# A change to a kernel

A Trainium2 kernel in Tile. Each change is traced through the code before it is run; then its result is given, and at the end why.

## The inputs

From the reference program:

~~~python
D_MODEL = 1024
BATCH = 1
SEQ = 2048
DEPTH = 1
CHUNK = 64
EPS = 1e-6
HEAD_DV = 64
MIX_W = D_MODEL
RET_W = MIX_W // 4
GLA_W = MIX_W // 4
HG_W = MIX_W - RET_W - GLA_W
RET_HEADS = RET_W // HEAD_DV
HG_HEADS = HG_W // HEAD_DV
GLA_HEADS = GLA_W // HEAD_DV
RET_DK = 64
HG_DK = 64
GLA_DK = HEAD_DV // 2
RET_KW = RET_HEADS * RET_DK
HG_FD = HG_HEADS * HG_DK
GLA_KW = GLA_HEADS * GLA_DK
GLA_RANK = 16
GLA_GATE_NORM = 16.0
ROPE_BASE = 10000.0
D_FF = 256 * ((8 * D_MODEL // 3 + 255) // 256)
CONV_W = 3
IN_SIZES = (RET_KW, RET_KW, RET_W, RET_W,
            HG_FD, HG_FD, HG_W, HG_W,
            GLA_KW, GLA_KW, GLA_W, GLA_W, GLA_RANK)
N_IN = sum(IN_SIZES)
kernel_name = "hybrid_ret_hgrn2_gla_convffn_adaln"
_drawn_inputs = setup_inputs
def setup_inputs(seed: int = 0) -> dict:
    key = jax.random.key(seed)
    ks = jax.random.split(key, 15)
    f32 = jnp.float32
    def nrm(k, shape, s):
        return jax.random.normal(k, shape, f32) * s
    return {
        "x": nrm(ks[0], (BATCH, SEQ, D_MODEL), 1.0),
        "c": nrm(ks[1], (BATCH, D_MODEL), 1.0),
        "w_in": nrm(ks[2], (DEPTH, D_MODEL, N_IN), D_MODEL ** -0.5),
        "w_gla_up": nrm(ks[3], (DEPTH, GLA_RANK, GLA_KW), GLA_RANK ** -0.5),
        "b_gla": nrm(ks[4], (DEPTH, GLA_KW), 0.01),
        "lb_logits": nrm(ks[5], (DEPTH, HG_FD), 0.5),
        "head_gain": 1.0 + nrm(ks[6], (DEPTH, MIX_W), 0.02),
        "w_out": nrm(ks[7], (DEPTH, MIX_W, D_MODEL), MIX_W ** -0.5),
        "w_ada": nrm(ks[8], (DEPTH, D_MODEL, 6 * D_MODEL), 0.5 * D_MODEL ** -0.5),
        "b_ada": nrm(ks[9], (DEPTH, 6 * D_MODEL), 0.01),
        "w_up": nrm(ks[10], (DEPTH, D_MODEL, 2 * D_FF), D_MODEL ** -0.5),
        "conv_w": nrm(ks[11], (DEPTH, CONV_W, 2 * D_FF), CONV_W ** -0.5),
        "conv_b": nrm(ks[12], (DEPTH, 2 * D_FF), 0.01),
        "w_down": nrm(ks[13], (DEPTH, D_FF, D_MODEL), D_FF ** -0.5),
        "final_gain": 1.0 + nrm(ks[14], (D_MODEL,), 0.02),
    }
def setup_inputs(seed=0):
    import zlib
    import numpy as np
    out = dict(_drawn_inputs(seed))
    spreads = {}
    factors = {'b_gla': 25.135,
     'head_gain': 71.122,
     'b_ada': 4.607,
     'conv_b': 106.994,
     'final_gain': 22.307}
    for name, (base, spread) in spreads.items():
        noise = np.random.default_rng([zlib.crc32(name.encode()), seed]).standard_normal(out[name].shape)
        drawn = base * np.exp(spread * noise) if base else spread * noise
        out[name] = __import__('jax').numpy.asarray(drawn.astype(out[name].dtype))
    for name, factor in factors.items():
        out[name] = (out[name] * factor).astype(out[name].dtype)
    return out
~~~

## The kernel

This version passes the check below. Parts that the changes do not touch are left out, as marked.

~~~python
import heapq
import math
from contextlib import ExitStack
import concourse.bass as bass
import concourse.tile as tile
from concourse import mybir
from concourse._compat import with_exitstack
F32 = mybir.dt.float32
F32R = mybir.dt.float32r
I32 = mybir.dt.int32
U32 = mybir.dt.uint32
AF = mybir.ActivationFunctionType
ALU = mybir.AluOpType
PSUM = bass.MemoryType.PSUM
P = 128
D = 1024
SEQ = 2048
KD = D // P
TB = 512
NB = SEQ // TB
NCH = TB // P
NCHUNK = SEQ // P
NS = NCH + 1
NTE, NTL = 6, 2
# ... lines 25 to 29 left out
SB = 2 * TB
ORDER = [("h", 0), ("g", 0), ("h", 1), ("h", 2), ("h", 3), ("r", 0), ("r", 1)]
KTILES = [t for kind, u in ORDER for t in {"h": [2 + u], "g": [6, 7], "r": [u]}[kind]]
# ... lines 33 to 36 left out
NRAW = 2
# ... lines 38 to 42 left out
class Clock:
    def __init__(self):
        self.t, self.n, self.due, self.line, self.busy = 0.0, 0, [], [], False
    def at(self, us, fn):
# ... lines 47 to 49 left out
        t, _, fn = heapq.heappop(self.due)
        self.t = max(self.t, t)
        fn()
    def adv(self, us):
        self.t += us
        while self.due and self.due[0][0] <= self.t:
            self._next()
    def until(self, done):
        while not done():
            self._next()
    def chain(self, gen, us):
        def step():
            for gap in gen:
                if gap is None:
                    self.busy = False
                    self._start()
                else:
                    self.at(gap, step)
                    return
        self.line.append((self.t + us, step))
        self._start()
    def _start(self):
        if not self.busy and self.line:
            self.busy = True
            t, step = self.line.pop(0)
            self.at(max(0.0, t - self.t), step)
@with_exitstack
def trunk(ctx, tc, xT, vecs, cvec, cst, rope, msk, wada, win, walow, wgla, wout, wup, wdown, out):
# ... lines 78 to 84 left out
    pt = sb("tmp", 1)
    px = sb("x", 1)
    mix = ctx.enter_context(ExitStack())
    pu = mix.enter_context(tc.tile_pool(name="unit", bufs=2))
    p1 = mix.enter_context(tc.tile_pool(name="const1", bufs=1))
    pp = ctx.enter_context(tc.tile_pool(name="ps", bufs=1, space=PSUM))
# ... lines 91 to 99 left out
    def tmp(name, shape=(P, 512)):
        return pt.tile(list(shape), F32, tag="te", name=name, bufs=NTE)
# ... lines 102 to 105 left out
    V, S, G, T = nc.vector, nc.scalar, nc.gpsimd, nc.tensor
# ... lines 107 to 116 left out
    def newton(x, y, n):
        V.tensor_scalar(y[:].bitcast(I32), x[:].bitcast(I32), -0.5, MAGIC, op0=ALU.mult, op1=ALU.add)
        a = small("nw", n)
        for _ in range(3):
            V.scalar_tensor_tensor(a[:], y[:], -0.5, y[:], op0=ALU.mult, op1=ALU.mult)
            V.tensor_tensor(a[:], a[:], x[:], op=ALU.mult)
            V.scalar_tensor_tensor(y[:], a[:], 1.5, y[:], op0=ALU.add, op1=ALU.mult)
# ... lines 124 to 133 left out
    V.tensor_scalar(oml[:], lb[:], -1.0, 1.0, op0=ALU.mult, op1=ALU.add)
# ... lines 135 to 137 left out
    S.activation(c_act[:], craw[:], AF.Sigmoid)
# ... lines 139 to 141 left out
    for g in (1, 4):
        V.tensor_scalar(bada1[:, 8 * g:8 * g + 8], bada1[:, 8 * g:8 * g + 8], 1.0, None, op0=ALU.add)
    def ada_load(m, early):
        if early:
            raw = pa.tile([P, D], F32, tag="a4k", name=f"wada{m}")
        else:
            raw = pw.tile([P, D], F32, tag="wraw", name=f"wada{m}", bufs=NRAW)
        nc.sync.dma_start(raw[:], wada[m])
        return raw
    def ada(m, raw=None):
        if raw is None:
            raw = ada_load(m, False)
        V.tensor_tensor_reduce(raw[:], raw[:], c_act[:], 1.0, bada1[:, m:m + 1], op0=ALU.mult, op1=ALU.add,
# ... lines 155 to 161 left out
    def ada_next():
        m = later.pop(0) if later else None
        if m is not None:
            ada(m)
    def piece(src, name, key, both=False, ahead=50):
        ada_next()
        with tc.high_priority(offset=ahead):
            hi = pw.tile([P, 1024], F32R, tag="whi", name="h" + name)
            lo = pw.tile([P, 1024], F32R, tag="wlo", name="l" + name)
            if key + "h" in kept:
                nc.sync.dma_start(hi[:].bitcast(F32), kept[key + "h"][:])
                nc.sync.dma_start(lo[:].bitcast(F32), kept[key + "l"][:])
                return hi, lo
            raw = pw.tile([P, 1024], F32, tag="wraw", name="r" + name, bufs=NRAW)
            nc.sync.dma_start(raw[:], src)
            S.copy(hi[:], raw[:])
            if key + "l" in kept:
                nc.sync.dma_start(lo[:].bitcast(F32), kept[key + "l"][:])
            else:
                V.tensor_tensor(lo[:], raw[:], hi[:], op=ALU.subtract)
                if both:
                    keep(key + "h", hi[:])
                keep(key + "l", lo[:])
        return hi, lo
    def split3(ps, lhs, rhs, first, last, more=False):
        T.matmul(ps, lhs[0], rhs[0], start=first, stop=False, skip_group_check=more)
        T.matmul(ps, lhs[0], rhs[1], start=False, stop=False, skip_group_check=more)
        T.matmul(ps, lhs[1], rhs[0], start=False, stop=last, skip_group_check=more)
    h = [None] * KD
    HALVES = [slice(0, TB // 2), slice(TB // 2, TB)]
    ready = {}
    def cf_gemm(name, i, parts=(slice(0, TB),)):
        if name in ready:
            return ready.pop(name)
        hi, lo = piece(win[i], name, f"i{i}")
        ps = acc_ps("ps" + name)
        for ts in parts:
            for k in range(KD):
                sl = slice(k * P, (k + 1) * P)
                split3(ps[:, ts], (hi[:, sl], lo[:, sl]), (h[k][:, 0, ts], h[k][:, 1, ts]), k == 0, k == KD - 1)
                adv(3 * M512)
        return ps
    def tf_gemm(name, i):
        if name in ready:
            return ready.pop(name)
        pss = [acc_ps(f"ps{name}_{j}") for j in range(NCH // 2)]
        for half in range(2):
            hi, lo = piece(win[i + half], f"{name}_{half}", f"i{i + half}")
            for c in range(NCH):
                o = pss[c // 2][:, (c % 2) * 256:(c % 2) * 256 + 256]
                for kk in range(4):
                    k = half * 4 + kk
                    sl = slice(kk * 256, (kk + 1) * 256)
                    cs = slice(c * P, (c + 1) * P)
                    split3(o, (h[k][:, 0, cs], h[k][:, 1, cs]), (hi[:, sl], lo[:, sl]),
                           k == 0 and c % 2 == 0, k == KD - 1 and c % 2 == 1)
# ... lines 218 to 228 stand in the diff
                nc.sync.dma_start(raw[:], src)
                hi = pw.tile([P, 2, 512], F32R, tag="whi", name=f"h{name}_{q4}")
                lo = pw.tile([P, 2, 512], F32R, tag="wlo", name=f"l{name}_{q4}")
                S.copy(hi[:], raw[:])
                key = f"t{i}_{q4}l"
                flat = lo[:].rearrange("p a n -> p (a n)")
                if key in kept:
                    nc.sync.dma_start(flat.bitcast(F32), kept[key][:])
                else:
                    V.tensor_tensor(lo[:], raw[:], hi[:], op=ALU.subtract)
                    keep(key, flat)
            for c in range(NCH):
                cs = slice(c * P, (c + 1) * P)
                for kk in range(2):
                    k = half * 4 + sub * 2 + kk
                    sl = slice(kk * 256, (kk + 1) * 256)
                    split3(pss[c][:].rearrange("p (a n) -> p a n", a=2), (h[k][:, 0, cs], h[k][:, 1, cs]),
                           (hi[:, :, sl], lo[:, :, sl]), k == 0, k == KD - 1)
                    adv(3 * M512)
        return pss
    def rstd(acc, name, bc, then, bank=None, gap=4.5):
        bank = bank or late_ps
        def first():
# ... lines 252 to 255 left out
            with tc.high_priority(offset=CHAIN):
                V.tensor_scalar(x[:], p[:, 0:NCH], 1.0 / D, EPS, op0=ALU.mult, op1=ALU.add)
                newton(x, r, NCH)
            clock.at(gap, lambda: second(r))
        def second(r):
# ... lines 261 to 263 left out
            S.copy(bc, p[:])
            then()
        return first
    def sumsq(acc, x, k, name, sl=slice(0, TB), first=None):
        if k == 0 if first is None else first:
            S.activation(acc[:, sl], x[:, sl], AF.Square)
        else:
            sq = late(f"sq{name}{k}")
            S.activation(sq[:, sl], x[:, sl], AF.Square)
            V.tensor_tensor(acc[:, sl], acc[:, sl], sq[:, sl], op=ALU.add)
# ... lines 274 to 280 left out
    def low(t, k):
        V.scalar_tensor_tensor(h[k][:, 1, :], t, SH1[:, k:k + 1], h[k][:, 0, :], op0=ALU.add, op1=ALU.subtract)
    xs = {}
    bc1 = {}
    done = set()
# ... lines 286 to 292 left out
    def startup():
        x, W, pending = [], {}, []
        for k in range(KD):
            x.append(x_tile(f"x0_{k}", k))
            nc.sync.dma_start(x[k], xT[0, :, k, :])
        raws = {}
        def weight(name, i, extra=False):
            raw = pw.tile([P, 1024], F32, tag="wraw", name="r" + name, bufs=NRAW)
            nc.sync.dma_start(raw[:], win[i])
            if extra:
                t = [pa.tile([P, 1024], F32R, tag="a4k", name=n + name) for n in "hl"]
            else:
                t = [pw.tile([P, 1024], F32R, tag="w" + n, name=n[0] + name) for n in ("hi", "lo")]
            W[name] = [*t, raw, i]
        def cast(name):
            S.copy(W[name][0][:], W[name][2][:])
        def low_part(name):
            hi, lo, raw, i = W[name]
            V.tensor_tensor(lo[:], raw[:], hi[:], op=ALU.subtract)
        def cond(m):
            ada(m, raws.pop(m))
# ... lines 314 to 325 left out
        ps = late_ps("ssn1_0")
# ... lines 327 to 329 left out
        V.tensor_scalar(ms[:], ps[:, 0:NCH], 1.0 / D, EPS, op0=ALU.mult, op1=ALU.add)
# ... lines 331 to 333 left out
        ps = late_ps("bcn1_0")
# ... lines 335 to 338 left out
        S.copy(bc[:], ps[:])
# ... lines 340 to 342 left out
        def put(kind, k, w):
            two = (0, 1) if w == 0 else (0,)
            if kind in "fq":
                sl = slice(k * P, (k + 1) * P)
                for p in two:
                    T.matmul((pf if kind == "f" else pq)[:], W[kind][w][:, sl], h[k][:, p, :],
                             start=k == 0 and w == 0 and p == 0, stop=k == KD - 1 and w == 1, skip_group_check=True)
            else:
                sl = slice((k % 4) * 256, (k % 4 + 1) * 256)
# ... lines 352 to 364 left out
        parts = {"f", "q"}, set()
        for k, (ld, first, then, wl) in enumerate(plan):
# ... lines 367 to 375 left out
            if k in (1, 4):
                name = "v0" if k == 1 else "v1"
                cast(name)
                parts[0].add(name)
            for m in then:
                cond(m)
            low(x[k], k)
            if wl:
                low_part(wl)
                parts[1].add(wl)
            pending += [(kind, k, w) for w in (0, 1) for kind in "fqv"]
# ... lines 387 to 390 left out
    def norm1_stat(b):
        acc = new_acc(f"n1_{b}")
        for k in range(KD):
            x = tmp(f"x{b}_{k}")
# ... lines 395 to 397 left out
        clock.at(22.0, rstd(acc, f"n1_{b}", bc1[b][:], lambda: done.add(("n1", b)), gap=8.0))
    def norm1_h(b):
        clock.until(lambda: ("n1", b) in done)
        for k in range(KD):
            t = tmp(f"xn{b}_{k}")
# ... lines 403 to 406 left out
    def new_qbd(name, rows):
        q = p1.tile([P, 2, TB], F32, tag="qbd", name="qb" + name, bufs=3)
        for hh in range(2):
            G.memset(q[64 * hh:64 * hh + 64, 1 - hh, :], 0.0)
            if rows[hh][1] - rows[hh][0] < 64:
                G.memset(q[64 * hh:64 * hh + 64, hh, :], 0.0)
        return q
    states = [p1.tile([P, NS, P], F32, tag=f"S{i}", name=f"S{i}") for i in range(7)]
# ... lines 415 to 437 stand in the diff
        S.activation(sq[:], o[:].rearrange("p c e -> p (c e)"), AF.Square)
        ms = small("oms" + name)
        V.tensor_reduce(ms[:], sq[:].rearrange("p (a e) -> p a e", e=64), axis=mybir.AxisListType.X, op=ALU.add)
        V.tensor_scalar(ms[:], ms[:], 1.0 / 64, EPS, op0=ALU.mult, op1=ALU.add)
        rs = small("ors" + name)
        newton(ms, rs, 8)
        V.tensor_tensor(o8, o8, rs[:].unsqueeze(2).to_broadcast([P, 8, 64]), op=ALU.mult)
        V.tensor_tensor(o[:], o[:], sg[:], op=ALU.mult)
    def transposed(b, pos, o, name):
        ps = late_ps("oT" + name)
# ... lines 448 to 450 left out
        g = vec[:, V_HG + pos:V_HG + pos + 1]
        S.activation(oT[:, 0, :], ps[:], AF.Copy, scale=g)
        V.scalar_tensor_tensor(oT[:, 1, :], ps[:], g, oT[:, 0, :], op0=ALU.mult, op1=ALU.subtract)
        oTs[b][pos] = oT
    def attn_out(name, b, attn, v, qn, Sst):
        ps = late_ps("o" + name)
# ... lines 457 to 467 left out
    def decays(f, e):
        cur, tree = f[:], []
        for s in LEVELS:
            ev = cur.rearrange("p (n t) -> p n t", t=2)
            tree.append(ev)
# ... lines 473 to 476 left out
    def gated(name, b, ui, pos, kq, decay, subs, qk, sel):
        Sst = states[ui]
        tree, cur = decay
        two = len(subs) > 1
        attns = []
        for i, _ in enumerate(subs):
            at = pa.tile([P, 8 * P], F32, tag="a4k", name=f"at{name}_{i}")
            G.memset(at[:], 0.0)
            attns.append(at)
        nh = 2 * len(subs)
        ps = late_ps("dt" + name)
        for c in range(NCH):
            T.matmul(ps[:, c * nh:(c + 1) * nh], qk[:, c * P:(c + 1) * P], sel, start=True, stop=True)
        dots = pu.tile([P, NCH * nh], F32, tag="dots", name="dot" + name, bufs=3)
        S.copy(dots[:], ps[:, 0:NCH * nh])
        adv(4 * MF)
# ... lines 493 to 499 stand in the diff
                    T.matmul(ps[:, c * P:(c + 1) * P].rearrange("p (h n s) -> p h n s", h=2, s=s),
                             kq[:, c * P:(c + 1) * P], rhs, start=True, stop=True)
                pss.append(ps)
# ... lines 503 to 509 stand in the diff
                V.tensor_tensor(kv, kv, ev[:, :, 1:2].to_broadcast([P, nn, s]), op=ALU.mult)
                for ps, at in zip(pss, attns):
                    dst = at[:].rearrange("p (a n t s) -> p a n t s", a=8, t=2, s=s)[:, :, :, 1, :]
                    src = ps[:].rearrange("p (a n s) -> p a n s", a=8, s=s)
                    if s >= 32:
                        for j0 in range(0, P, 2 * s):
                            S.copy(dst[j0:j0 + s, :, j0 // (2 * s), :], src[j0:j0 + s, :, j0 // (2 * s), :])
                    else:
                        mk = m_all[:, li * 64:li * 64 + 64].rearrange("p (n s) -> p n s", s=s)
# ... lines 519 to 536 stand in the diff
            with tc.high_priority(offset=CHAIN):
                for c in range(NCH):
                    for hh, (r0, r1) in enumerate(rows):
                        es = slice(64 * hh, 64 * hh + 64)
                        dst = Sst[r0:r1, (b * NCH + c + 1) % NS, es]
                        u = ps[r0:r1, c * P + hh * 64:c * P + hh * 64 + 64]
                        if b == 0 and c == 0:
                            V.tensor_copy(dst, u)
                        elif c < NCH - 1 or b < NB - 1:
                            V.scalar_tensor_tensor(dst, Sst[r0:r1, (b * NCH + c) % NS, es], cur[r0:r1, c:c + 1], u,
                                                   op0=ALU.mult, op1=ALU.add)
# ... lines 548 to 554 stand in the diff
            dd = dots[:].rearrange("p (c h) -> p c h", h=nh)[:, :, 2 * i:2 * i + 2]
            o4 = o[:].rearrange("p c (h e) -> p c h e", e=64)
            with tc.high_priority(offset=CHAIN):
                V.tensor_tensor(o4, v[:].rearrange("p c (h e) -> p c h e", e=64),
                                dd.unsqueeze(3).to_broadcast([P, NCH, 2, 64]), op=ALU.mult)
            ps = attn_out(f"{name}_{i}", b, at, v, q[:, 0, :], Sst)
            adv(12 * MF)
            with tc.high_priority(offset=CHAIN):
                V.tensor_tensor(o[:].rearrange("p c e -> p (c e)"), o[:].rearrange("p c e -> p (c e)"), ps[:],
                                op=ALU.add)
                post(o, sg, f"{name}_{i}")
            os.append(o)
        yield None
        for i, o in enumerate(os):
# ... lines 569 to 575 stand in the diff
        e = pu.tile([P, TB], F32, tag="e", name="e" + nm)
        ps = cf_gemm("hf" + nm, 4 * u + 1)
        sf, sn = tmp("sf" + nm), tmp("sn" + nm)
        S.activation(sf[:], ps[:], AF.Sigmoid)
        S.activation(sn[:], ps[:], AF.Sigmoid, scale=-1.0)
        V.tensor_scalar(f[:], sf[:], oml[:, u:u + 1], lb[:, u:u + 1], op0=ALU.mult, op1=ALU.add)
        V.tensor_scalar(kq[:], sn[:], oml[:, u:u + 1], None, op0=ALU.mult)
        ps = cf_gemm("hq" + nm, 4 * u)
        sq = tmp("sq" + nm)
        S.activation(sq[:], ps[:], AF.Sigmoid)
        V.tensor_tensor(sq[:], ps[:], sq[:], op=ALU.mult)
        qk = tmp("qk" + nm)
        V.tensor_tensor(qk[:], sq[:], kq[:], op=ALU.mult)
        rows = [(0, 64), (64, 128)]
        q = new_qbd(nm, rows)
        V.tensor_tensor(sq[:], sq[:], f[:], op=ALU.mult)
        for hh, (r0, r1) in enumerate(rows):
            S.copy(q[r0:r1, hh, :], sq[r0:r1, :])
# ... lines 594 to 600 stand in the diff
        raw = pt.tile([P, KD, 16], F32, tag="te", name="alraw", bufs=NTE)
        nc.sync.dma_start(raw[:], walow)
        S.copy(alow[:, :, 0:16], raw[:])
        V.tensor_tensor(alow[:, :, 16:32], raw[:], alow[:, :, 0:16], op=ALU.subtract)
        nc.sync.dma_start(gup[0:16, :], wgla)
        nc.sync.dma_start(gup[16:32, :], wgla)
    def unit_g(b, pos):
        nm = f"g{b}"
        kq = pu.tile([P, TB], F32, tag="k", name="k" + nm, bufs=3)
        f = pu.tile([P, TB], F32, tag="f", name="f" + nm, bufs=3)
        e = pu.tile([P, TB], F32, tag="e", name="e" + nm)
        ps = acc_ps("al" + nm)
# ... lines 613 to 616 left out
        al = tmp("al" + nm, (32, TB))
        S.copy(al[:], ps[0:32, :])
        ps = cf_gemm("ak" + nm, 17)
        S.mul(kq[:], ps[:], 32.0 ** -0.5)
        ps = cf_gemm("aq" + nm, 16)
        qs = tmp("q" + nm)
        S.copy(qs[:], ps[:])
        ps = early_ps("z" + nm)
        T.matmul(ps[:], gup[:], al[:], start=True, stop=True)
        adv(4 * M512)
        z, t = tmp("z" + nm), tmp("zt" + nm)
# ... lines 628 to 633 left out
        qk = tmp("qk" + nm)
        V.tensor_tensor(qk[:], qs[:], kq[:], op=ALU.mult)
        V.tensor_tensor(qs[:], qs[:], f[:], op=ALU.mult)
        decay = decays(f, e)
        subs = []
        for i in range(2):
            rows = [(32 * i, 32 * i + 32), (64 + 32 * i, 96 + 32 * i)]
            q = new_qbd(f"{nm}_{i}", rows)
            for hh, (r0, r1) in enumerate(rows):
                S.copy(q[r0:r1, hh, :], qs[r0:r1, :])
# ... lines 644 to 651 stand in the diff
        if r == 0:
            rots[b] = pu.tile([P, NCH, 2, 32], F32, tag="rope", name="rope" + nm, bufs=1)
            nc.sync.dma_start(rots[b][:], rope[b])
        cos, sin = (rots[b][:, :, i, :] for i in range(2))
        kk = pu.tile([P, NCH, P], F32, tag="kk", name="kk" + nm)
        kc = pu.tile([P, TB], F32, tag="k", name="kc" + nm, bufs=3)
        q = new_qbd(nm, [(0, 64), (64, 128)])
        vsg = tok_tiles(nm)
        pss = tf512("qkvg" + nm, 22 + 4 * r)
        a, bb = ([tmp(f"{n}{i}{nm}") for i in range(2)] for n in ("ra", "rb"))
# ... lines 662 to 668 stand in the diff
            x4 = x[:].rearrange("p (c g t n) -> p c g t n", c=NCH, t=2, n=32)
            y4 = y[:].rearrange("p (c g t n) -> p c g t n", c=NCH, t=2, n=32)
            V.tensor_tensor(y4[:, :, :, 0, :], x4[:, :, :, 1, :], s4, op=ALU.mult)
            V.tensor_tensor(y4[:, :, :, 1, :], x4[:, :, :, 0, :], s4, op=ALU.mult)
            V.tensor_tensor(x8, x8, cos.unsqueeze(2).to_broadcast([P, NCH, 4, 32]), op=ALU.mult)
            V.tensor_tensor(x4[:, :, :, 0, :], x4[:, :, :, 0, :], y4[:, :, :, 0, :], op=ALU.subtract)
            V.tensor_tensor(x4[:, :, :, 1, :], x4[:, :, :, 1, :], y4[:, :, :, 1, :], op=ALU.add)
        kd = c_all[:, C_KD + 2 * r:C_KD + 2 * r + 2]
        V.tensor_tensor(kk[:].rearrange("p c (h n) -> p c h n", n=64),
                        a[1][:].rearrange("p (c h n) -> p c h n", c=NCH, n=64),
# ... lines 679 to 685 stand in the diff
        for c in range(NCH):
            T.transpose(qps[:, c * P:(c + 1) * P], a[:, c * P:(c + 1) * P], ident)
        for c in range(NCH):
            T.transpose(kps[:, c * P:(c + 1) * P], kk[:, c, :], ident)
        qn = pu.tile([P, TB], F32, tag="f", name="qn" + nm, bufs=3)
        with tc.high_priority(offset=CHAIN):
            S.copy(kc[:], kps[:])
            S.copy(q[0:64, 0, :], qps[0:64, :])
            S.copy(q[64:128, 1, :], qps[64:128, :])
            S.activation(qn[:], qps[:], AF.Copy, scale=gc)
        ps = late_ps("u" + nm)
        for c in range(NCH):
            T.matmul(ps[:, c * P:(c + 1) * P], kk[:, c, :], v[:, c, :], start=True, stop=True)
        with tc.high_priority(offset=CHAIN):
            for c in range(NCH):
# ... lines 701 to 703 left out
                src = Sst[:, (b * NCH + c) % NS, :]
                for hh in range(2):
# ... lines 706 to 710 left out
                    else:
                        V.scalar_tensor_tensor(d, src[r0:r0 + 64, r0:r0 + 64], gc[r0:r0 + 64, :], u,
                                               op0=ALU.mult, op1=ALU.add)
        adv(12 * MF)
        yield 3.5
        at = pa.tile([P, 8 * P], F32, tag="a4k", name="at" + nm)
        for j in range(NCH // 2):
# ... lines 718 to 722 left out
            with tc.high_priority(offset=CHAIN):
                V.tensor_tensor(at[:, j * 512:(j + 1) * 512].rearrange("p (a n) -> p a n", n=P),
# ... lines 725 to 727 left out
        yield 3.0
        ps = attn_out(nm, b, at, v, qn, Sst)
        o = pu.tile([P, NCH, P], F32, tag="o", name="o" + nm)
        qd = c_all[:, C_QD + 2 * r:C_QD + 2 * r + 2]
        with tc.high_priority(offset=CHAIN):
# ... lines 733 to 735 left out
            post(o, sg, nm)
        adv(12 * MF)
        yield None
        yield POST_GAP
        transposed(b, pos, o, nm)
# ... lines 741 to 751 left out
    def weight_sums(kind, n):
        src = wdown if kind == "d" else wup
        t1, t2, t3 = (px.tile([P, SB], F32, tag="xy", name=f"ws{kind}{n}_{i}", bufs=4) for i in range(3))
        nc.sync.dma_start(t1[:], src[2 * n])
        nc.sync.dma_start(t2[:], src[2 * n + 1])
        a11, a12, a21, a22 = t1[:, 0:512], t1[:, 512:1024], t2[:, 0:512], t2[:, 512:1024]
        s1, s2 = t3[:, 0:512], t3[:, 512:1024]
        V.tensor_tensor(s1, a21, a22, op=ALU.add)
        V.tensor_tensor(s2, s1, a11, op=ALU.subtract)
        V.tensor_tensor(a11, a11, a21, op=ALU.subtract)
        V.tensor_tensor(a12, a12, s2, op=ALU.subtract)
        d = new_sums((kind, n))
        nc.sync.dma_start(d[:, 0:2, :].rearrange("p a n -> p (a n)"), t3[:])
        nc.sync.dma_start(d[:, 2:4, :].rearrange("p a n -> p (a n)"), t1[:])
    def out_piece(b, half, i):
        return piece(wout[half * 4 + i], f"wo{b}_{half}_{i}", f"o{half * 4 + i}",
                     both=True, ahead=250 if (b, half) == (0, 0) else 600 if (b, half) == (NB - 1, 1) else 50)
    def out_part(b, half, wp, ps, m, ks):
        ops = oTs[b][4 * half:4 * half + 4]
        for k in ks:
            ws = slice(k * 256 + (m % 2) * P, k * 256 + (m % 2) * P + P)
            split3(ps[:], (wp[0][:, ws], wp[1][:, ws]), (ops[k][:, 0, :], ops[k][:, 1, :]), k == 0, k == 3, True)
            adv(3 * M512)
    def out_begin(b, half, i):
        wp = out_piece(b, half, i)
        pss = [acc_ps(f"y{b}_{half}_{m}") for m in (2 * i, 2 * i + 1)]
        for m, ps in zip((2 * i, 2 * i + 1), pss):
            out_part(b, half, wp, ps, m, range(3))
        return wp, pss
    def out_half(b, half, acc=None, after_pieces=None, begun=()):
        for i in range(4):
            wp, pss = begun[i] if i < len(begun) else (out_piece(b, half, i), None)
            if i == 3 and after_pieces:
                after_pieces()
            for m in (2 * i, 2 * i + 1):
                if half == 0:
                    x1[m] = x_tile(f"x1_{b}_{m}", m)
                    nc.sync.dma_start(x1[m], xT[b, :, m, :])
                ps = pss[m % 2] if pss else acc_ps(f"y{b}_{half}_{m}")
                out_part(b, half, wp, ps, m, range(3, 4) if pss else range(4))
                with tc.high_priority(offset=HOT):
                    V.scalar_tensor_tensor(x1[m], ps[:], G1[:, m:m + 1], x1[m], op0=ALU.mult, op1=ALU.add)
                if half == 1:
# ... lines 795 to 797 left out
    def out_finish(b, after_pieces=None, begun=()):
        acc = new_acc(f"n2_{b}")
        out_half(b, 1, acc, after_pieces, begun)
        rows = list(x1)
        bc = px.tile([P, TB], F32, tag="bc2", name=f"bc2_{b}", bufs=1)
        def then():
            with tc.high_priority(offset=HOT if b < NB - 1 else -100):
                for m in range(KD):
                    nc.sync.dma_start(x1d[b, m][:], rows[m])
                    t = rows[m] if b == NB - 1 else tmp(f"t2_{b}_{m}")[:]
                    V.scalar_tensor_tensor(t, rows[m], SC2[:, m:m + 1], bc[:], op0=ALU.mult, op1=ALU.mult)
                    S.activation(t, t, AF.Identity, bias=SH2[:, m:m + 1])
                    nc.sync.dma_start(h2d[b, m][:], t)
            done.add(("n2", b))
        clock.at(4.0, rstd(acc, f"n2_{b}", bc[:], then if b else lambda: put_off.append(then), gap=8.0 if b < NB - 1 else 4.5))
# ... lines 813 to 816 left out
    def hc_tile(name):
        pool, tag, bufs, whole = hc_room.pop(0)
# ... lines 819 to 821 left out
        hi, lo = (pool.tile([P, 512], F32R, tag=tag, name=n + name, bufs=bufs) for n in "hl")
        return hi[:], lo[:]
    def w4_tile(name):
        tag, bufs = take("w4", W4)
# ... lines 826 to 830 left out
    def split(src, hi, lo):
        S.copy(hi, src)
        V.tensor_tensor(lo, src, hi, op=ALU.subtract)
        return hi, lo
# ... lines 835 to 842 left out
    def up_op(A, s, f, i, src):
        t = w4_tile(f"A{s}_{f}_{i}")
        A[i] = split(src, t[:, 0:512], t[:, 512:1024])
    def product(ps, A, B, i, first):
        for k in range(4):
            sl = slice(k * P, (k + 1) * P)
# ... lines 849 to 852 left out
    def early_sums(k):
        t1, t2 = (px.tile([P, SB], F32, tag="xy", name=f"es{k}_{i}", bufs=4) for i in range(2))
        b11, b12, b21, b22 = t1[:, 0:TB], t1[:, TB:SB], t2[:, 0:TB], t2[:, TB:SB]
        for dst, src in ((b11, h2d[0, k]), (b12, h2d[1, k]), (b22, h2d[1, k + 4]), (b21, h2d[0, k + 4])):
            nc.sync.dma_start(dst, src[:])
        def op(i, src):
            t = px.tile([P, SB], F32R, tag="xy", name=f"eo{k}_{i}", bufs=4)
            split(src, t[:, 0:TB], t[:, TB:SB])
            made[i, k] = pdr.tile([P, SB], F32, tag=f"made{i}_{k}", name=f"made{i}_{k}")
            nc.sync.dma_start(made[i, k][:], t[:].bitcast(F32))
        V.tensor_tensor(b11, b12, b11, op=ALU.subtract)
        op(5, b11)
        V.tensor_tensor(b11, b22, b11, op=ALU.subtract)
        op(6, b11)
        V.tensor_tensor(b12, b22, b12, op=ALU.subtract)
        op(7, b12)
        V.tensor_tensor(b21, b21, b11, op=ALU.subtract)
        op(4, b21)
    def fetch_made(B, i):
        for k in range(4):
            B[i, k] = hc_tile(f"B0_{i}_{k}")
            for j, t in enumerate(B[i, k]):
# ... lines 875 to 898 stand in the diff
                later += range(24, 40)
            if b == 1 and i == 3:
# ... lines 901 to 907 stand in the diff
                early_sums(i - 1)
            if b and i >= (4 if b == 1 else 1):
                for _ in range(2 if b == 2 or (b, i) == (1, 6) else 1):
                    weight_sums(*jobs.pop(0))
        if b + 1 < NB:
            norm1_h(b + 1)
        else:
            B = low_inputs(0, tmp)
# ... lines 916 to 924 left out
    for i, ps in zip((1, 2), begun):
# ... lines 926 to 929 left out
    with tc.high_priority(offset=100):
        out_begun.append(out_begin(NB - 1, 1, 1))
# ... lines 932 to 939 left out
    def raw_half(src, name):
        t = pg.tile([P, 512], F32, tag="graw", name=name, bufs=4)
        nc.sync.dma_start(t[:], src)
        return t[:]
    def up_op_in(B, i, k, src):
        B[i, k] = split(src[:], *hc_tile(f"B1_{i}_{k}"))
    def up_inputs(B):
        def raw(t, k, why):
# ... lines 948 to 950 left out
        op = lambda i, k, src: up_op_in(B, i, k, src)
        for i in (1, 2):
            for k in range(4):
                op(i, k, raw(0, k + 4 * (i - 1), "a"))
                yield
        for k in range(4):
            b11, b12, b22 = raw(0, k, "b"), raw(1, k, "b"), raw(1, k + 4, "b")
            V.tensor_tensor(b11[:], b12[:], b11[:], op=ALU.subtract)
            op(5, k, b11)
            yield
# ... lines 961 to 963 left out
            yield
            V.tensor_tensor(b12[:], b22[:], b12[:], op=ALU.subtract)
            op(7, k, b12)
            yield
# ... lines 968 to 979 left out
    def up_weights(s, f, A=None, rv=None, rg=None):
        nm = f"{s}_{f}"
        op = lambda i, src: up_op(A, s, f, i, src)
        half = lambda n, j: raw_half(wup[2 * f + n][:, 512 * j:512 * j + 512], f"r{n}{j}_{nm}")
        if A is None:
            A = {}
            rv = half(0, 0), half(0, 1)
# ... lines 987 to 989 left out
        if ("u", f) in sums:
            for i, (t, j) in zip((6, 5, 7, 4, 3), ((s2, 1), (s1, 0), (s3, 2), (None, 1), (s4, 3))):
                if t is None:
                    op(4, half(1, 1))
# ... lines 994 to 997 left out
        rg = rg or (half(1, 0), half(1, 1))
        d = new_sums(("u", f))
        V.tensor_tensor(s1[:], rg[0], rg[1], op=ALU.add)
# ... lines 1001 to 1008 left out
        for j, t in enumerate((s1, s2, s3, s4)):
            nc.sync.dma_start(d[:, j, :], t[:])
        return A
    def conv(s, u, t, y):
        cw = vec2[:, 3 * t:3 * t + 3]
        S.activation(y[:], u[:, 2:SB + 2], AF.Identity, bias=vec2[:, V_CB - V_CW + t:V_CB - V_CW + t + 1], scale=cw[:, 2:3])
        V.scalar_tensor_tensor(y[:], u[:, 1:SB + 1], cw[:, 1:2], y[:], op0=ALU.mult, op1=ALU.add)
        V.scalar_tensor_tensor(y[:], u[:, 0:SB], cw[:, 0:1], y[:], op0=ALU.mult, op1=ALU.add)
# ... lines 1017 to 1019 left out
    def up_second(st):
        s, f, A, B, X, Z, u2, uv, ug = st
        nm = f"{s}_{f}"
        product(X, A, B, 4, False)
        with tc.high_priority(offset=HOT):
            S.copy(ug[:, 2:514], X[:])
        product(Z, A, B, 3, False)
        with tc.high_priority(offset=HOT):
            V.tensor_tensor(uv[:, 514:SB + 2], Z[:], u2[:], op=ALU.add)
# ... lines 1029 to 1032 left out
        sg = ug[:, 2:SB + 2]
        S.activation(sg, yg[:], AF.Sigmoid)
        V.tensor_tensor(yv[:], yv[:], yg[:], op=ALU.mult)
        V.tensor_tensor(yv[:], yv[:], sg, op=ALU.mult)
# ... lines 1037 to 1048 left out
    def up_first(s, f, A, B, before, begun=None):
        nm = f"{s}_{f}"
# ... lines 1051 to 1061 left out
        with tc.high_priority(offset=HOT):
            S.copy(m1[:], X[:])
        if before is not None:
# ... lines 1065 to 1067 left out
        with tc.high_priority(offset=HOT):
            V.tensor_tensor(uv[:, 2:514], Y[:], m1[:], op=ALU.add)
        product(X, A, B, 6, False)
        with tc.high_priority(offset=HOT):
            S.copy(u2[:], X[:])
        product(Z, A, B, 5, True)
        product(X, A, B, 7, False)
        with tc.high_priority(offset=HOT):
            S.copy(u3[:], X[:])
            V.tensor_tensor(ug[:, 514:SB + 2], Z[:], u3[:], op=ALU.add)
        return s, f, A, B, X, Z, u2, uv, ug
    def up_stage(s, A, B, begun=None):
        before = None
# ... lines 1081 to 1103 left out
    def down_norm(s, h, y, acc, bc, bank=None):
        b = 2 * s + h
        order = [6, 7, 0, 1, 2, 3, 4, 5] if h == 0 else range(KD)
        def scale(m):
            V.scalar_tensor_tensor(y[h, m], y[h, m], vec2[:, V_FG - V_CW + m:V_FG - V_CW + m + 1], bc[:], op0=ALU.mult, op1=ALU.mult)
            G.dma_start(out[b, :, m, :], y[h, m])
            if m == order[-1]:
                done.add(("n3", b))
        def then():
            for i, m in enumerate(order):
                clock.at(2.0 * i, lambda m=m: scale(m))
        clock.at(7.0 if h else 10.0, rstd(acc, f"n3_{b}", bc[:], then, bank=bank, gap=4.5 if h else 8.0))
    def last_operands(s):
        r = []
        for k in range(NF // 2):
            nm = f"{s}_3_{k}"
            with tc.high_priority(offset=60):
                ra = raw_half(sums["d", k][:, BLOCK[3], :], "rd" + nm)
                at = pa.tile([P, 1024], F32R, tag="a4k", name="dA" + nm) if k < 8 else w4_tile("dA" + nm)
                A = split(ra, at[:, 0:512], at[:, 512:1024])
# ... lines 1124 to 1127 left out
                r.append((A, split(rb[:], bt[:, 0, :], bt[:, 1, :])))
        return r
    def last_product(s, y, acc):
        ops = last_operands(s)
        n = TB // 2
        def run(banks, ps, cols, cost):
            for k, (A, B) in enumerate(ops):
                for p, bank in zip(ps, banks):
                    sl = slice(p * P, (p + 1) * P)
                    split3(bank, [a[:, sl] for a in A], [x[:, cols] for x in B], k == 0, k == len(ops) - 1)
                    adv(3 * cost)
        def add(bank, p, cols, last=False):
            with tc.high_priority(offset=HOT):
                V.scalar_tensor_tensor(y[1, p][:, cols], bank, G2[:, p:p + 1], y[1, p][:, cols], op0=ALU.mult,
                                       op1=ALU.add)
                if not last:
                    sumsq(acc, y[1, p], p, f"n3_{s}_1_", sl=cols, first=False)
                    return
                sq = late(f"sqn3_{s}_1_{p}")
                S.activation(sq[:, cols], y[1, p][:, cols], AF.Square)
                return sq
        def sums_of(p, t, src, first):
            for c in range(2):
                T.matmul(p[:, c:c + 1], src[:, t * n + c * P:t * n + (c + 1) * P], ones, start=first and c == 0,
                         stop=not first and c == 1, skip_group_check=True)
        def norm(t, p, sq, banks):
            cols = slice(t * n, (t + 1) * n)
            def first():
                sums_of(p, t, sq, False)
                x, r = small(f"msn3_{t}", 2), small(f"rsn3_{t}", 2)
                with tc.high_priority(offset=HOT):
                    V.tensor_scalar(x[:], p[:, 0:2], 1.0 / D, EPS, op0=ALU.mult, op1=ALU.add)
                    newton(x, r, 2)
                clock.at(4.0, lambda: second(r))
            def scale(m, bc):
                V.scalar_tensor_tensor(y[1, m][:, cols], y[1, m][:, cols], vec2[:, V_FG - V_CW + m:V_FG - V_CW + m + 1], bc[:, 0:n],
                                       op0=ALU.mult, op1=ALU.mult)
                if m % 2:
                    src = y["pair", m // 2][:].rearrange("p (a n) -> p a n", a=2)
                    nc.sync.dma_start(out[2 * s + 1, :, m - 1:m + 1, cols], src[:, :, cols])
                if t == 1 and m == KD - 1:
                    done.add(("n3", 2 * s + 1))
            def second(r):
# ... lines 1171 to 1173 left out
                for m in range(KD):
                    clock.at(0.6 * m, lambda m=m: scale(m, bc))
            return first
        whole = slice(0, TB)
        banks = [lev_ps(f"dL{p}") for p in range(2)]
        run([b[:] for b in banks], (0, 1), whole, M512)
        for p, b in enumerate(banks):
            add(b[:], p, whole)
        for t, (one, bank) in enumerate(((late_ps, lev_ps), (acc_ps, late_ps))):
            cols = slice(t * n, (t + 1) * n)
            banks = [one(f"dL{t}_{p}") for p in range(2)]
            run([banks[0][:, 0:n]], (2,), cols, M256)
            add(banks[0][:, 0:n], 2, cols)
            p = bank(f"ssn3_{s}_1_{t}")
            clock.at(2.6, lambda p=p, t=t: sums_of(p, t, acc, True))
            run([banks[1][:, 0:n]], (3,), cols, M256)
            clock.at(2.0, norm(t, p, add(banks[1][:, 0:n], 3, cols, True), bank))
    def down_stage(s, between):
        X = [acc_ps(f"dX{s}_{p}") for p in range(4)]
        y = None
        accs = [px.tile([P, TB], F32, tag=t, name=f"n3a{s}_{h}", bufs=1) for h, t in enumerate(("ssacc", "bc2"))]
        for i in (1, 2, 6, 5, 7, 4, 3):
# ... lines 1196 to 1199 left out
            if i in (2, 5, 3):
                ps = [f(f"dY{s}_{i}_{p}") for p, f in enumerate((lev_ps, lev_ps, late_ps, late_ps))]
            for k in range(NF // 2):
                nm = f"{s}_{i}_{k}"
                with tc.high_priority(offset=60):
                    bl = BLOCK[i]
                    src = wdown[2 * k + bl[0]][:, 512 * bl[1]:512 * bl[1] + 512] if i in (1, 2, 4) else \
                        sums["d", k][:, bl, :]
                    ra = raw_half(src, "rd" + nm)
                    at = w4_tile("dA" + nm)
                    hi, lo = split(ra, at[:, 0:512], at[:, 512:1024])
# ... lines 1211 to 1214 left out
                for p in range(4):
                    sl = slice(p * P, (p + 1) * P)
                    split3(ps[p][:], (hi[:, sl], lo[:, sl]), B, k == 0 and i in (1, 2, 5, 3), k == NF // 2 - 1,
# ... lines 1218 to 1222 left out
            with tc.high_priority(offset=HOT):
                for p in range(4):
                    for h, m in INTO[i]:
                        V.scalar_tensor_tensor(y[h, m + p], ps[p][:], G2[:, m + p:m + p + 1], y[h, m + p], op0=ALU.mult,
                                               op1=ALU.add)
# ... lines 1228 to 1250 left out
    tmp = late = t2m
# ... lines 1252 to 1258 left out
    for _ in ahead:
# ... lines 1260 to 1264 left out
def _constants(np):
# ... lines 1266 to 1284 left out
    for n, r0 in enumerate((0, 64, 32, 96)):
# ... lines 1286 to 1293 left out
def _pack(np, a):
# ... lines 1295 to 1297 left out
    rq, rk, rv, rg, hq, hf, hi, hg, aq, ak, av, ag, al = (w[:, off[i]:off[i + 1]] for i in range(13))
# ... lines 1299 to 1304 left out
    win = []
    for u in range(4):
        win += [cf(c(hq, u)), cf(c(hf, u))] + tf(c(hi, u), c(hg, u))
    win += [cf(aq[:, perm]), cf(ak[:, perm])]
    for i in range(2):
        win += tf(c(av, i), c(ag, i))
    for r in range(2):
        win += tf(c(rq, r), c(rk, r)) + tf(c(rv, r), c(rg, r))
# ... lines 1313 to 1319 left out
    for n in FCH:
        w_ = 8 // n * P
        blk = wd[f0:f0 + n].reshape(n, P, D // w_, w_).transpose(2, 1, 0, 3)
        wdown.append(blk.reshape(n, P, 1024))
# ... lines 1324 to 1330 left out
    r = {
# ... lines 1332 to 1334 left out
        "win": np.stack(win), "walow": walow, "wgla": a["w_gla_up"][0][:, perm],
# ... lines 1336 to 1338 left out
def _build(arrays):
    import concourse.bacc as bacc
    nc = bacc.Bacc("TRN2", target_bir_lowering=False, num_devices=1)
    aps = [nc.dram_tensor(n, a.shape, mybir.dt.from_np(a.dtype), kind="ExternalInput").ap()
           for n, a in arrays.items()]
    out = nc.dram_tensor("out", (NB, P, KD, TB), F32, kind="ExternalOutput").ap()
# ... lines 1345 to 1355 left out
~~~

## The check

Each version is built for the chip and then run in the instruction-level simulator with its race detector on. The run must end, and the outputs must be finite and agree with the reference within bounds. A version can fail by a data race, a semaphore race, a deadlock, NaN or inf, wrong values, a read of memory that it has not written, or a refusal by the build. The simulator fills memory that was never written with NaN and refuses most reads of bytes that still belong to an earlier tile. Tile gives a tile its slot at its first write; tiles of one tag take their slots in the order in which the code first writes them, while other ready work may be reordered; a deadlock over slots is found when the kernel is built. The race detector takes semaphore waits and drains, with what follows from them, as order. Queue order serves between TensorE's matmuls and transposes, except in the row-tile case below; on another engine it does not order a compute instruction's write after an earlier compute instruction's read, whatever the distance. It also counts as data races, when nothing orders them, two engines on one PSUM bank and 32-partition quadrant, reads included; two matmuls from different row tiles of one tiling mode into one bank and quadrant; and two Pool instructions in which different Q7 cores both read or both write the same 16 partitions, the cores being counted from each operand's start partition. A wait on an engine's compute instruction covers its earlier compute instructions. Most reads of SBUF or PSUM bytes last written under another tensor's name are refused, padding included.

## Change 1, to the kernel above

~~~diff
--- before.py
+++ after.py
@@ -218,11 +218,11 @@
                     if kk % 2:
                         adv(6 * M256)
         return pss
-    def tf512(name, i):
+    def tf512(name, i, step=2):
         pss = [acc_ps(f"ps{name}_{c}") for c in range(NCH)]
         for q4 in range(4):
             half, sub = q4 // 2, q4 % 2
-            src = win[i + half:i + half + 3:2][:, :, sub * 512:(sub + 1) * 512].rearrange("a p n -> p a n")
+            src = win[i + half:i + half + step + 1:step][:, :, sub * 512:(sub + 1) * 512].rearrange("a p n -> p a n")
             ada_next()
             with tc.high_priority(offset=50):
                 raw = pw.tile([P, 2, 512], F32, tag="wraw", name=f"r{name}_{q4}", bufs=NRAW)
@@ -415,23 +415,26 @@
     for st in states:
         G.memset(st[:], 0.0)
     def tok_tiles(name):
-        return (pu.tile([P, NCH, P], F32, tag="v", name="v" + name, bufs=3),
-                pu.tile([P, NCH, P], F32, tag="sg", name="sg" + name, bufs=3))
-    def tok_evac(vsg, pss):
-        v, sg = vsg
+        t = pu.tile([P, NCH, 256], F32, tag="v", name="v" + name, bufs=3)
+        return t[:, :, 0:P], t[:, :, P:256], (t, name)
+    landed = set()
+    def swish(name, sg):
+        t = tmp("sw" + name)[:].rearrange("p (c n) -> p c n", n=P)
+        S.activation(t, sg, AF.Sigmoid)
+        V.tensor_tensor(sg, sg, t, op=ALU.mult)
+    def tok_evac(name, vsg, pss):
+        v, sg, both = vsg
         for j, ps in enumerate(pss):
-            p3 = ps[:].rearrange("p (c n) -> p c n", n=256)
-            c2 = slice(2 * j, 2 * j + 2)
-            S.copy(v[:, c2, :], p3[:, :, 0:P])
-            S.activation(sg[:, c2, :], p3[:, :, P:256], AF.Sigmoid)
-            V.tensor_tensor(sg[:, c2, :], sg[:, c2, :], p3[:, :, P:256], op=ALU.mult)
-    def tok_evac4(vsg, pss, at):
-        v, sg = vsg
+            S.copy(both[0][:, 2 * j:2 * j + 2, :], ps[:].rearrange("p (c n) -> p c n", n=256))
+        swish(name, sg)
+        landed.add(both[1])
+    def tok_evac4(name, units, pss):
         for c, ps in enumerate(pss):
-            gate = ps[:, at + P:at + 256]
-            S.copy(v[:, c, :], ps[:, at:at + P])
-            S.activation(sg[:, c, :], gate, AF.Sigmoid)
-            V.tensor_tensor(sg[:, c, :], sg[:, c, :], gate, op=ALU.mult)
+            for at, (v, sg, both) in units:
+                S.copy(both[0][:, c, :], ps[:, at:at + 256])
+        for at, (v, sg, both) in units:
+            swish(f"{name}{at}", sg)
+            landed.add(both[1])
     def post(o, sg, name):
         o8 = o[:].rearrange("p c (h e) -> p (c h) e", e=64)
         sq = late("osq" + name)
@@ -493,7 +496,7 @@
         for li, s in enumerate(LEVELS):
             nb = 64 // s
             pss = []
-            for q, rows, v, sg in subs:
+            for q, rows, v, sg, _ in subs:
                 ps = lev_ps(f"lv{name}_{s}")
                 for c in range(NCH):
                     rhs = q[:, :, c * P:(c + 1) * P].rearrange("p h (n t s) -> p h n t s", t=2, s=s)[:, :, :, 1, :]
@@ -503,7 +506,7 @@
             with tc.high_priority(offset=CHAIN):
                 ev = tree[li]
                 nn = TB // (2 * s)
-                for q, rows, v, sg in subs:
+                for q, rows, v, sg, _ in subs:
                     qv = q[:].rearrange("p h (n t s) -> p h n t s", t=2, s=s)[:, :, :, 1, :]
                     V.tensor_tensor(qv, qv, ev[:, :, 0:1].unsqueeze(1).to_broadcast([P, 2, nn, s]), op=ALU.mult)
                 kv = kq[:].rearrange("p (n t s) -> p n t s", t=2, s=s)[:, :, 0, :]
@@ -519,18 +522,20 @@
                         V.copy_predicated(dst, mk.unsqueeze(1).to_broadcast([P, 8, nb, s]), src)
             adv(4 * len(subs) * MF)
             yield LEVEL_GAP[two]
+        while any(sub[-1][1] not in landed for sub in subs):
+            yield 1.5
         ps = late_ps("kT" + name)
         for c in range(NCH):
             T.transpose(ps[:, c * P:(c + 1) * P], kq[:, c * P:(c + 1) * P], ident)
         kT = pu.tile([P, NCH, P], F32, tag="kT", name="kT" + name, bufs=1)
         with tc.high_priority(offset=CHAIN):
             S.copy(kT[:].rearrange("p c n -> p (c n)"), ps[:])
-            for q, rows, v, sg in subs:
+            for q, rows, v, sg, _ in subs:
                 r0, r1 = rows[1]
                 S.copy(q[r0:r1, 0, :], q[r0:r1, 1, :])
         adv(4 * MF)
         yield 1.8
-        for q, rows, v, sg in subs:
+        for q, rows, v, sg, _ in subs:
             ps = late_ps("u" + name)
             for c in range(NCH):
                 T.matmul(ps[:, c * P:(c + 1) * P], kT[:, c, :], v[:, c, :], start=True, stop=True)
@@ -548,7 +553,7 @@
         adv(4 * len(subs) * MF)
         yield 2.2
         os = []
-        for i, ((q, rows, v, sg), at) in enumerate(zip(subs, attns)):
+        for i, ((q, rows, v, sg, _), at) in enumerate(zip(subs, attns)):
             if i:
                 yield 2.2
             o = pu.tile([P, NCH, P], F32, tag="o", name=f"o{name}_{i}")
@@ -569,7 +574,7 @@
             yield POST_GAP if i == 0 else 3.0
             transposed(b, pos + i, o, f"{name}_{i}")
             adv(4 * MF)
-    def unit_h(b, u, pos):
+    def unit_h(b, u, pos, then=None):
         nm = f"h{b}_{u}"
         kq = pu.tile([P, TB], F32, tag="k", name="k" + nm, bufs=3)
         f = pu.tile([P, TB], F32, tag="f", name="f" + nm, bufs=3)
@@ -594,7 +599,12 @@
         decay = decays(f, e)
         subs = [(q, rows, *tok_tiles(nm))]
         clock.chain(gated(nm, b, u, pos, kq, decay, subs, qk, selh), 9.0 if b == u == 0 else 6.0)
-        tok_evac(subs[0][2:], tf_gemm("vg" + nm, 4 * u + 2))
+        if then is None:
+            tok_evac(nm, subs[0][2:], tf_gemm("vg" + nm, 4 * u + 2))
+            return
+        other = then(subs[0][2:])
+        if other is not None:
+            tok_evac4(nm, [(0, other), (256, subs[0][2:])], tf512("vg" + nm, 4 * u - 2, 4))
     alow = p1.tile([P, KD, 32], F32R, tag="alow", name="alow")
     gup = p1.tile([32, P], F32, tag="gup", name="gup")
     def gla_weights():
@@ -644,8 +654,7 @@
             subs.append((q, rows, *tok_tiles(f"{nm}_{i}")))
         clock.chain(gated(nm, b, 4, pos, kq, decay, subs, qk, selg), 14.0)
         pss = tf512(f"vg{nm}", 18)
-        for i in range(2):
-            tok_evac4(subs[i][2:], pss, 256 * i)
+        tok_evac4(nm, [(256 * i, subs[i][2:]) for i in range(2)], pss)
     rots = {}
     def unit_r(b, r, pos):
         nm = f"r{b}_{r}"
@@ -662,7 +671,7 @@
         for c, ps in enumerate(pss):
             S.copy(a[0][:, c * P:(c + 1) * P], ps[:, 0:P])
             S.copy(a[1][:, c * P:(c + 1) * P], ps[:, P:256])
-        tok_evac4(vsg, pss, 256)
+        tok_evac4(nm, [(256, vsg)], pss)
         s4 = sin.unsqueeze(2).to_broadcast([P, NCH, 2, 32])
         for x, y in zip(a, bb):
             x8 = x[:].rearrange("p (c g n) -> p c g n", c=NCH, n=32)
@@ -679,7 +688,7 @@
                         kd.unsqueeze(1).unsqueeze(3).to_broadcast([P, NCH, 2, 64]), op=ALU.mult)
         clock.chain(retention(nm, b, r, pos, a[0], kk, kc, q, vsg), 11.0)
     def retention(nm, b, r, pos, a, kk, kc, q, vsg):
-        v, sg = vsg
+        v, sg, _ = vsg
         Sst = states[5 + r]
         gc = c_all[:, C_GC + r:C_GC + r + 1]
         qps, kps = lev_ps("qT" + nm), lev_ps("kT" + nm)
@@ -875,24 +884,32 @@
                 G.dma_start(t.bitcast(F32), made[i, k][:, j * TB:(j + 1) * TB])
     oTs = [[None] * KD for _ in range(NB)]
     mk = {"h": unit_h, "g": lambda b, u, pos: unit_g(b, pos), "r": unit_r}
+    held = []
+    def first_of_two(vsg):
+        held.append(vsg)
+    def second_of_two(vsg):
+        return held.pop()
     PE, DVE, ACT, SP = (getattr(mybir.EngineType, n) for n in ("PE", "DVE", "Activation", "SP"))
     ctx.enter_context(tc.manual_schedule(engines={PE}))
     with tc.manual_schedule(engines={DVE, ACT, SP}):
         W0 = startup()
     nc.sync.dma_start(m_all[:], msk[:, 0:320])
     gla_weights()
-    for hi, lo, raw, i in W0.values():
+    for hi, lo, raw, i in (W0["f"], W0["q"]):
         keep(f"i{i}l", lo[:])
     jobs = [job for k in range(NF // 2) for job in (("d", k), ("u", 2 * k + 1))]
     for b in range(NB):
-        pos = 0
         if b == 2:
             later += range(40, 48)
-        for i, (kind, u) in enumerate(ORDER):
+        for i in range(len(ORDER)) if b == 0 else (0, 2, 1, 3, 4, 5, 6):
+            kind, u = ORDER[i]
+            pos = i + (i > 1)
             if i == len(ORDER) - 3 and b + 1 < NB:
                 norm1_stat(b + 1)
-            mk[kind](b, u, pos)
-            pos += 2 if kind == "g" else 1
+            if kind == "h" and (b or u > 1):
+                unit_h(b, u, pos, second_of_two if u % 2 else first_of_two)
+            else:
+                mk[kind](b, u, pos)
             if b == 0 and i == 2:
                 later += [16, 17, 18, 19, 20, None, 21, None, 22, None, 23]
             if b == 1 and i == 0:
@@ -901,7 +918,7 @@
                 assert not later
                 clock.until(lambda: put_off)
                 put_off.pop()()
-            if i == 0 and b:
+            if i == 2 and b:
                 clock.until(lambda: None not in oTs[b - 1])
                 out_finish(b - 1)
             if b == NB - 1 and 1 <= i <= 4:
~~~

### Trace

1. Hunks in order.
 - `tf512` gains `step=2`, and the slice of `win` becomes `i+half : i+half+step+1 : step`.
 - `tok_tiles` makes one `[P, NCH, 256]` tile (tag "v", bufs 3) in place of tags "v" and "sg". `tok_evac` and `tok_evac4` now copy 256 columns on ScalarE. `swish` uses a new "te" tile. `landed` is a set of names.
 - `gated`: five-field unpacking, and a polling loop `while any(sub[-1][1] not in landed ...)` before kT.
 - `unit_h`: `then` defers the v/gate GEMM, and a pair shares `tf512(..., 4*u-2, 4)`.
 - `unit_g`, `unit_r` and `retention`: new signatures.
 - Driver: `held`, keep only for "f" and "q", unit order `(0, 2, 1, 3, 4, 5, 6)` for b > 0, `pos = i + (i > 1)`, and `out_finish(b-1)` moved from i == 0 to i == 2.

2. Weight slice. With step 2 the stop is `i+half+3`, as before. For u=1, i=2: half 0 gives `win[2:7:4]` = 2, 6; half 1 gives `win[3:8:4]` = 3, 7. `tf_gemm` used `4*u+2` and the next one, which is 2, 3 for u=0 and 6, 7 for u=1. For u=3, i=10: 10, 14 and 11, 15. `raw` is `[P, 2, 512]` and gets exactly two blocks each time. Closed.

3. Which half goes to whom? The moving operand `hi[:, :, sl]` is `[P, 2, 256]`, so bank columns 0..255 belong to the lower block. `[(0, other), (256, subs[0][2:])]` gives columns 0 to the held, lower u. Within 256, v is 0..127 and the gate 128..255, as the old `p3[:, :, 0:P]` split had it. `both[0][:, c, :]` is `[P, 256]`, matching `ps[:, at:at+256]`. The output is 512 fp32 per bank, which the Trainium skill gives as the matmul limit.

4. Flags. `k == 0` for q4=0, kk=0 starts each bank once; kk=1 there has k=1. The last is k=7. One group per bank, so no partial sum loses its bits.

5. Keys. `t{i}_{q4}l` with i in {2, 10, 18, 22, 26} does not clash. t10 is first made in b=0 by h3 and t2 in b=1 by h1; both take the subtract-and-keep branch. Dropping keep for `v0` and `v1` removes i2l and i3l. Their only readers were `tf_gemm` for h0 in b > 0, which is no longer called. In b=0, h0 takes the result from `ready`, by name "vgh0_0". `W0["f"]` and `W0["q"]` are entries that `put` indexes by kind.

6. Positions. i=0 gives 0, i=1 gives 1 (g fills 1 and 2), i=2 gives 3, then 4, 5, 6, 7. All eight are filled, in either order. `KTILES` order stays matched.

7. First writes and reads. Is v read before it is written? kT and the u matmuls come after the loop on `landed`, and `landed.add` comes after all copies and `swish` in code order. The earlier part of `gated` uses q, kq, qk and tree only. `o4` and `post` come later still. Retention is chained after `tok_evac4`. No read precedes its write in code, so the dependencies are recorded.

8. Does the poll spin for ever? `_next` runs inside `adv` and `until`. Between the first and second of a pair the `until` calls are as follows. For h0/h1 there is none, because `out_finish` and its `until` sit after i == 2. For h2/h3 in b=1 there is `clock.until(lambda: put_off)` with h2 held. put_off is filled by `clock.at(4.0, rstd(...))`, separate from the chain line, so polling at 1.5 steps does not stop it. The remaining `until` on `oTs[b-1]` runs when both names have landed. `held` is pushed and popped in turn: h0/h1, h2/h3.

9. The assert in b=1 at i == 3. In b=0 after i == 2 there are 11 entries; h2 takes 2, h3 2+4, r0 4, r1 4 = 16, so the list empties. In b=1 after i=0, 16 entries are added. Then h1 takes 2+4 = 6, `out_finish` has four pieces = 4, g 2+4 = 6, h2 2: 18 ≥ 16. `assert not later` holds. G1 entries 16..23 are used up by r0 (8 taken by h3, the other three of the 11 in r0), exactly as before the change.

10. Slots of tag "v", 3 of 4096 bytes against 3+3 of 2048: no growth. Sequence in b ≥ 1: h0, h1, g0, g1, h2, h3, r0, r1. g1 needs h0 done. h0's last v reads are emitted in its chain shortly after landing, while `out_finish` and g's GEMMs advance the clock. The h2/h3 evacuation needs h1 and g0: between g's chain start and it lie g's `tf512`, four cf GEMMs and the pair's `tf512`. That is about the same distance as the old h2 evacuation from g. r1 needs h2, which only waited for landing.

11. Slots of "qbd" (3) and "e" (2). h3's q now waits for g0's q, and h3's e for g's e, about one `tf_gemm` earlier than h2 did before. Can that make a cycle? The writers are GpSimd, ScalarE and VectorE work. PE work depending on h3's q or e is in h3's chain, which the line places after g's chain. The pair's `tf512` needs neither. A stall is possible, a cycle is not.

12. "te", 6 slots. In `unit_r`: a0, a1, sw and two bb are 5; a qk and, for r1, r0's a0 may still be waiting for their chains. At the pair: h2's qk, h3's qk and two sw tiles, 4. Names `sw...` are distinct. Each qk is freed by the dots at chain start.

13. "xy" after the move. In b=2, i == 2 now runs `weight_sums` immediately after `out_finish(1)`, before `then()` has read the rows of x1. If x_tile shares the tag (that line is left out), the new tile waits for those reads. They depend on PE statistics and bc, not on the weight sums, and SP and VectorE are not in manual order here, so it is not a cycle. `early_sums` is called with 1, 0, 2, 3: all four k, each with its own `made{i}_{k}`; h2d[0] and h2d[1] come from blocks 1 and 2. The jobs count: 4 + 12 + 6 = 22, unchanged.

14. oT slots: the allocation is left out. At the delayed `out_finish`, four of block b-1 plus h0 and h1 may be live, 6. A block before its first out half can already hold about that many or more.

15. Operands. `v[:]` and `sg[:]` are now strided views; rearranging `(h e)` splits only the contiguous last dim. The ScalarE copies read PSUM and write SBUF fp32, which is legal. `swish` is SBUF only. PSUM readers now use one engine per bank in evacuation.

16. Weighing: indices, flags, unit positions, ada counts and landing order all close. The riskiest access is the chain's v read of a deferred unit, closed by `while any(sub[-1][1] not in landed ...)`. What remains is a slot cycle through unseen bufs, with no printed line showing one. A pass is forecast.

Verdict before the run: it passes the check (chance of passing: 82 in 100).

### Result

The version passed the check. It also gave the right result on a Trainium2 chip.

## Why change 1 passed

A near version read memory that it had not written, or went out of bounds:

~~~text
RuntimeError: Attempt to read data for sbuf tensor vh1_0_3152 (id: 370) accessed memory that's potentially conflicting with
  - vh0_3_1795 (line 418, id: 217)
~~~

From that version to this one:

~~~diff
--- before.py
+++ after.py
@@ -417,5 +417,6 @@
     def tok_tiles(name):
         t = pu.tile([P, NCH, 256], F32, tag="v", name="v" + name, bufs=3)
-        return t[:, :, 0:P], t[:, :, P:256], t
+        return t[:, :, 0:P], t[:, :, P:256], (t, name)
+    landed = set()
     def swish(name, sg):
         t = tmp("sw" + name)[:].rearrange("p (c n) -> p c n", n=P)
@@ -425,12 +426,14 @@
         v, sg, both = vsg
         for j, ps in enumerate(pss):
-            S.copy(both[:, 2 * j:2 * j + 2, :], ps[:].rearrange("p (c n) -> p c n", n=256))
+            S.copy(both[0][:, 2 * j:2 * j + 2, :], ps[:].rearrange("p (c n) -> p c n", n=256))
         swish(name, sg)
+        landed.add(both[1])
     def tok_evac4(name, units, pss):
         for c, ps in enumerate(pss):
             for at, (v, sg, both) in units:
-                S.copy(both[:, c, :], ps[:, at:at + 256])
+                S.copy(both[0][:, c, :], ps[:, at:at + 256])
         for at, (v, sg, both) in units:
             swish(f"{name}{at}", sg)
+            landed.add(both[1])
     def post(o, sg, name):
         o8 = o[:].rearrange("p c (h e) -> p (c h) e", e=64)
@@ -520,4 +523,6 @@
             adv(4 * len(subs) * MF)
             yield LEVEL_GAP[two]
+        while any(sub[-1][1] not in landed for sub in subs):
+            yield 1.5
         ps = late_ps("kT" + name)
         for c in range(NCH):
~~~

In the paired units the chain starts before its v and gate values exist. `clock.chain(gated(...))` is queued in `unit_h`. A first unit then only stores its views in `held`; the second unit's `tf512("vg" + nm, 4 * u - 2, 4)` and `tok_evac4` write both tiles. Meanwhile every `adv` in the second unit's `cf_gemm` moves the clock, and the first unit's levels, kT and `T.matmul(... kT[:, c, :], v[:, c, :] ...)` can be emitted before those copies.

Tile gives a slot at the first write, so a read emitted earlier finds another tile there. The near version ran into this: the read of `vh1_0`, the held unit of block 1, met bytes of `vh0_3`. That the reader is the u matmul is likely, since it is the first use of v in `gated`; the message does not name it.

Here `landed.add(both[1])` follows all copies and the unit's own `swish` in code order, and `while any(sub[-1][1] not in landed for sub in subs): yield 1.5` holds the generator before kT. The poll ends because the second unit's emission does not wait on the first unit's chain. The `clock.until` inside the h2/h3 pair waits on `put_off`, filled by a separate `clock.at`. The rule on slots comes from the description of the check; the message fits it but does not state it.

The trace in hindsight. The forecast was right. Steps 7 and 8 decided it: every v read in `gated` comes after the loop, and the loop ends. Two wordings are false, neither harmful. Step 1 says "`unit_g`, `unit_r` and `retention`: new signatures"; their `def` lines are unchanged, only calls and unpacking inside them differ. Step 7 says the earlier part of `gated` "uses q, kq, qk and tree only"; it also uses `sel`, `dots`, `attns` and `m_all`, though not v or sg. Recounted and right: 16 ada pops against 11, 18 against 16, and 22 jobs. Steps 13 and 14 rested partly on left-out allocations, and step 14's "about that many" was a guess; the pass settles that no slot cycle arises in the build. The chip run gave the right result.

To carry over. When a change defers the write of a tile past the start of a clock-driven generator that reads it, check that a line holds the generator until the write has been emitted, and that nothing the writer waits on needs that generator.
